# Rescheduling of the four late adaLN modulation rounds in layer-0 attention: new units, swapped weight staging buffers, a new PSUM bank for the first round

A Trainium2 kernel in raw Bass, reviewed for correctness before it was run.

## The reference

~~~python
import math
import jax, jax.numpy as jnp
from jax import lax
import numpy as np
D_MODEL = 1024
BATCH = 1
SEQ = 512
DEPTH = 2
GRID_W = 64
CTX_LEN = 256
N_EVEN = (DEPTH + 1) // 2
N_ODD = DEPTH // 2
EPS = 1e-6
NA_HEADS = 8
NA_HEAD_DIM = 64
D_A = NA_HEADS * NA_HEAD_DIM
NA_WIN_H_MAX = 8
NA_WIN_W = 16
D_B = 512
CONV_WIDTH = 31
D_IN_AB = 3 * D_A + 2 * D_B
ML_HEADS = 8
ML_QK_DIM = 64
ML_V_DIM = 128
D_CQK = ML_HEADS * ML_QK_DIM
D_CV = ML_HEADS * ML_V_DIM
ML_SHORT_CONV = 5
ML_CHUNK = 128
D_IN_C = 2 * D_CQK + 2 * D_CV + 4 * ML_HEADS
ROPE_BASE = 10000.0
D_FF = ((math.ceil(8 * D_MODEL / 3) + 255) // 256) * 256
kernel_name = 'hybrid_na_conformer_mlstm_dit_block'
def rms_norm(x, g):
    xf = x.astype(jnp.float32)
    y = xf * lax.rsqrt(jnp.mean(xf * xf, axis=-1, keepdims=True) + EPS)
    return (y * g.astype(jnp.float32)).astype(x.dtype)
def layer_norm(x, g, b):
    xf = x.astype(jnp.float32)
    mu = jnp.mean(xf, axis=-1, keepdims=True)
    var = jnp.mean(jnp.square(xf - mu), axis=-1, keepdims=True)
    y = (xf - mu) * lax.rsqrt(var + EPS)
    return (y * g.astype(jnp.float32) + b.astype(jnp.float32)).astype(x.dtype)
def modulate(x, g, shift, scale):
    return rms_norm(x, g) * (1 + scale) + shift
def depthwise_conv(x, w, b):
    width = w.shape[0]
    pad = width // 2
    y = lax.conv_general_dilated(x, w[:, None, :].astype(x.dtype), window_strides=(1,),
                                 padding=[(pad, width - 1 - pad)],
                                 dimension_numbers=('NWC', 'WIO', 'NWC'),
                                 feature_group_count=x.shape[-1])
    return y + b
def rope_1d(xa, pos):
    nf = xa.shape[-1] // 2
    inv = ROPE_BASE ** (-jnp.arange(nf, dtype=jnp.float32) / nf)
    ang = pos.astype(jnp.float32)[:, None] * inv[None, :]
    cos = jnp.cos(ang)[None, :, None, :]
    sin = jnp.sin(ang)[None, :, None, :]
    x1 = xa[..., :nf].astype(jnp.float32)
    x2 = xa[..., nf:].astype(jnp.float32)
    return jnp.concatenate([x1 * cos - x2 * sin, x1 * sin + x2 * cos], axis=-1).astype(xa.dtype)
def axial_rope(x, row_pos, col_pos):
    half = x.shape[-1] // 2
    return jnp.concatenate([rope_1d(x[..., :half], row_pos), rope_1d(x[..., half:], col_pos)], axis=-1)
def swiglu(h, w_gate, w_up, w_down):
    return (jax.nn.silu(h @ w_gate) * (h @ w_up)) @ w_down
def neighbourhood_attention(q, k, v, k_ctx, v_ctx, rpb):
    B, T, H, dh = q.shape
    rows = T // GRID_W
    win_h = min(NA_WIN_H_MAX, rows)
    n_loc = win_h * NA_WIN_W
    qg = q.reshape(B, rows, GRID_W, H, dh)
    kg = k.reshape(B, rows, GRID_W, H, dh)
    vg = v.reshape(B, rows, GRID_W, H, dh)
    col = jnp.arange(GRID_W)
    c0 = jnp.clip(col - NA_WIN_W // 2, 0, GRID_W - NA_WIN_W)
    col_idx = c0[:, None] + jnp.arange(NA_WIN_W)[None, :]
    col_rel = col_idx - col[:, None] + (NA_WIN_W - 1)
    rpb_cols = rpb[:, :, col_rel]
    def row_block(r):
        r0 = jnp.clip(r - win_h // 2, 0, rows - win_h)
        q_r = lax.dynamic_index_in_dim(qg, r, axis=1, keepdims=False)
        k_rows = lax.dynamic_slice_in_dim(kg, r0, win_h, axis=1)
        v_rows = lax.dynamic_slice_in_dim(vg, r0, win_h, axis=1)
        k_win = k_rows[:, :, col_idx]
        v_win = v_rows[:, :, col_idx]
        s_loc = jnp.einsum('bchd,bacwhd->bhcaw', q_r, k_win).astype(jnp.float32)
        row_rel = r0 + jnp.arange(win_h) - r + (NA_WIN_H_MAX - 1)
        bias = jnp.take(rpb_cols, row_rel, axis=1).transpose(0, 2, 1, 3)
        s_loc = (s_loc + bias[None].astype(jnp.float32)).reshape(B, H, GRID_W, n_loc)
        s_ctx = jnp.einsum('bchd,bnhd->bhcn', q_r, k_ctx).astype(jnp.float32)
        p = jax.nn.softmax(jnp.concatenate([s_loc, s_ctx], axis=-1), axis=-1).astype(v.dtype)
        p_loc = p[..., :n_loc].reshape(B, H, GRID_W, win_h, NA_WIN_W)
        p_ctx = p[..., n_loc:]
        return (jnp.einsum('bhcaw,bacwhd->bchd', p_loc, v_win)
                + jnp.einsum('bhcn,bnhd->bchd', p_ctx, v_ctx))
    o = lax.map(row_block, jnp.arange(rows))
    return o.transpose(1, 0, 2, 3, 4).reshape(B, T, H * dh)
def na_conv_mixer(h_lat, h_ctx, w_in, q_g, k_g, rpb, conv_w, conv_b, ln_g, ln_b, w_out, ctx_out):
    def project(h):
        B, T, _ = h.shape
        q, k, v, u, gt = jnp.split(h @ w_in, [D_A, 2 * D_A, 3 * D_A, 3 * D_A + D_B], axis=-1)
        heads = lambda a: a.reshape(B, T, NA_HEADS, NA_HEAD_DIM)
        q = rms_norm(heads(q), q_g) * NA_HEAD_DIM ** -0.5
        k = rms_norm(heads(k), k_g)
        return q, k, heads(v), u * jax.nn.sigmoid(gt)
    def conv_module(glu):
        y = depthwise_conv(glu, conv_w, conv_b)
        return jax.nn.silu(layer_norm(y, ln_g, ln_b))
    qc, kc, vc, glu_c = project(h_ctx)
    ql, kl, vl, glu_l = project(h_lat)
    att_lat = neighbourhood_attention(ql, kl, vl, kc, vc, rpb)
    out_lat = jnp.concatenate([att_lat, conv_module(glu_l)], axis=-1) @ w_out
    out_ctx = None
    if ctx_out:
        B, N = qc.shape[:2]
        s = jnp.einsum('bnhd,bmhd->bhnm', qc, kc).astype(jnp.float32)
        p = jax.nn.softmax(s, axis=-1).astype(vc.dtype)
        att_c = jnp.einsum('bhnm,bmhd->bnhd', p, vc).reshape(B, N, D_A)
        out_ctx = jnp.concatenate([att_c, conv_module(glu_c)], axis=-1) @ w_out
    return out_lat, out_ctx
def mlstm_chunkwise(q, k, v, ig, lf, state, return_h):
    B, H, T, dk = q.shape
    L = min(ML_CHUNK, T)
    nc = T // L
    def chunks(a):
        a = a.astype(jnp.float32).reshape(a.shape[:2] + (nc, L) + a.shape[3:])
        return jnp.moveaxis(a, 2, 0)
    causal = jnp.tril(jnp.ones((L, L), dtype=bool))
    def step(carry, xs):
        S, n, m = carry
        qc, kc, vc, igc, lfc = xs
        b = jnp.cumsum(lfc, axis=-1)
        b_end = b[..., -1]
        w_end = b_end[..., None] - b + igc
        m_new = jnp.maximum(b_end + m, jnp.max(w_end, axis=-1))
        decay = jnp.exp(b_end + m - m_new)
        wk = jnp.exp(w_end - m_new[..., None])
        S_new = decay[..., None, None] * S + jnp.einsum('bhl,bhlk,bhlv->bhkv', wk, kc, vc)
        n_new = decay[..., None] * n + jnp.einsum('bhl,bhlk->bhk', wk, kc)
        if not return_h:
            return (S_new, n_new, m_new), None
        g = b + m[..., None]
        dmat = jnp.where(causal, b[..., :, None] - b[..., None, :] + igc[..., None, :], -jnp.inf)
        m_q = jnp.maximum(g, jnp.max(dmat, axis=-1))
        p = jnp.exp(dmat - m_q[..., None]) * jnp.einsum('bhik,bhjk->bhij', qc, kc)
        inter = jnp.exp(g - m_q)
        num = inter[..., None] * jnp.einsum('bhik,bhkv->bhiv', qc, S) + jnp.einsum('bhij,bhjv->bhiv', p, vc)
        den = inter * jnp.einsum('bhik,bhk->bhi', qc, n) + jnp.sum(p, axis=-1)
        h = num / jnp.maximum(jnp.abs(den), jnp.exp(-m_q))[..., None]
        return (S_new, n_new, m_new), h
    carry, h = lax.scan(step, state, (chunks(q), chunks(k), chunks(v), chunks(ig), chunks(lf)))
    if return_h:
        h = jnp.moveaxis(h, 0, 2).reshape(B, H, T, -1)
    return h, carry
def mlstm_mixer(h_lat, h_ctx, w_in, conv_w, conv_b, gate_b, norm_g, w_out, row_pos, col_pos, ctx_out):
    def project(h, use_rope):
        B, T, _ = h.shape
        qk, v, o, gates = jnp.split(h @ w_in, [2 * D_CQK, 2 * D_CQK + D_CV, 2 * D_CQK + 2 * D_CV], axis=-1)
        qk = jax.nn.silu(depthwise_conv(qk, conv_w, conv_b))
        q, k = jnp.split(qk, 2, axis=-1)
        q = q.reshape(B, T, ML_HEADS, ML_QK_DIM) * ML_QK_DIM ** -0.5
        k = k.reshape(B, T, ML_HEADS, ML_QK_DIM)
        if use_rope:
            q = axial_rope(q, row_pos, col_pos)
            k = axial_rope(k, row_pos, col_pos)
        v = v.reshape(B, T, ML_HEADS, ML_V_DIM)
        heads = lambda a: jnp.transpose(a, (0, 2, 1, 3))
        g = jnp.transpose(gates.astype(jnp.float32) + gate_b.astype(jnp.float32), (0, 2, 1))
        ig_f, ig_b, fg_f, fg_b = jnp.split(g, 4, axis=1)
        return (heads(q), heads(k), heads(v), o, ig_f, ig_b,
                jax.nn.log_sigmoid(fg_f), jax.nn.log_sigmoid(fg_b))
    rev = lambda a: jnp.flip(a, axis=2)
    qc, kc, vc, oc, igf_c, igb_c, lff_c, lfb_c = project(h_ctx, False)
    ql, kl, vl, ol, igf_l, igb_l, lff_l, lfb_l = project(h_lat, True)
    B, H = ql.shape[:2]
    zero = (jnp.zeros((B, H, ML_QK_DIM, ML_V_DIM), jnp.float32),
            jnp.zeros((B, H, ML_QK_DIM), jnp.float32),
            jnp.zeros((B, H), jnp.float32))
    hcf, st_f = mlstm_chunkwise(qc, kc, vc, igf_c, lff_c, zero, ctx_out)
    hcb, st_b = mlstm_chunkwise(rev(qc), rev(kc), rev(vc), rev(igb_c), rev(lfb_c), zero, ctx_out)
    hlf, _ = mlstm_chunkwise(ql, kl, vl, igf_l, lff_l, st_f, True)
    hlb, _ = mlstm_chunkwise(rev(ql), rev(kl), rev(vl), rev(igb_l), rev(lfb_l), st_b, True)
    def finish(h, o):
        Bh, Hh, T, dv = h.shape
        h = rms_norm(jnp.transpose(h, (0, 2, 1, 3)), norm_g.reshape(Hh, dv)).reshape(Bh, T, Hh * dv)
        return (h.astype(o.dtype) * jax.nn.sigmoid(o)) @ w_out
    out_lat = finish(hlf + rev(hlb), ol)
    out_ctx = finish(hcf + rev(hcb), oc) if ctx_out else None
    return out_lat, out_ctx
def setup_inputs(seed: int = 0) -> dict:
    key = jax.random.key(seed)
    ks = iter(jax.random.split(key, 40))
    nrm = lambda shape, s: jax.random.normal(next(ks), shape, jnp.float32) * s
    D = D_MODEL
    inp = {}
    inp['x'] = nrm((BATCH, SEQ, D), 1.0)
    inp['c'] = nrm((BATCH, D), 1.0)
    inp['ctx'] = nrm((BATCH, CTX_LEN, D), 1.0)
    inp['c_ctx'] = nrm((D,), 1.0)
    inp['ada_w'] = nrm((DEPTH, D, 6 * D), 0.5 * D ** -0.5)
    inp['ada_b'] = nrm((DEPTH, 6 * D), 0.02)
    inp['norm_mix_g'] = 1.0 + nrm((DEPTH, D), 0.02)
    inp['norm_ffn_g'] = 1.0 + nrm((DEPTH, D), 0.02)
    inp['ffn_w_gate'] = nrm((DEPTH, D, D_FF), D ** -0.5)
    inp['ffn_w_up'] = nrm((DEPTH, D, D_FF), D ** -0.5)
    inp['ffn_w_down'] = nrm((DEPTH, D_FF, D), D_FF ** -0.5)
    inp['ab_w_in'] = nrm((N_EVEN, D, D_IN_AB), D ** -0.5)
    inp['na_q_norm_g'] = 1.0 + nrm((N_EVEN, NA_HEAD_DIM), 0.02)
    inp['na_k_norm_g'] = 1.0 + nrm((N_EVEN, NA_HEAD_DIM), 0.02)
    inp['na_rpb'] = nrm((N_EVEN, NA_HEADS, 2 * NA_WIN_H_MAX - 1, 2 * NA_WIN_W - 1), 0.1)
    inp['conv_w'] = nrm((N_EVEN, CONV_WIDTH, D_B), CONV_WIDTH ** -0.5)
    inp['conv_b'] = nrm((N_EVEN, D_B), 0.02)
    inp['conv_ln_g'] = 1.0 + nrm((N_EVEN, D_B), 0.02)
    inp['conv_ln_b'] = nrm((N_EVEN, D_B), 0.02)
    inp['ab_w_out'] = nrm((N_EVEN, D_A + D_B, D), (D_A + D_B) ** -0.5)
    inp['ml_w_in'] = nrm((N_ODD, D, D_IN_C), D ** -0.5)
    inp['ml_conv_w'] = nrm((N_ODD, ML_SHORT_CONV, 2 * D_CQK), ML_SHORT_CONV ** -0.5)
    inp['ml_conv_b'] = nrm((N_ODD, 2 * D_CQK), 0.02)
    inp['ml_gate_b'] = jnp.concatenate([nrm((N_ODD, 2 * ML_HEADS), 0.1),
                                        3.0 + nrm((N_ODD, 2 * ML_HEADS), 0.5)], axis=-1)
    inp['ml_norm_g'] = 1.0 + nrm((N_ODD, D_CV), 0.02)
    inp['ml_w_out'] = nrm((N_ODD, D_CV, D), D_CV ** -0.5)
    return inp
def reference(x, c, ctx, c_ctx, ada_w, ada_b, norm_mix_g, norm_ffn_g, ffn_w_gate, ffn_w_up, ffn_w_down,
              ab_w_in, na_q_norm_g, na_k_norm_g, na_rpb, conv_w, conv_b, conv_ln_g, conv_ln_b, ab_w_out,
              ml_w_in, ml_conv_w, ml_conv_b, ml_gate_b, ml_norm_g, ml_w_out):
    T = x.shape[1]
    t = jnp.arange(T)
    row_pos = t // GRID_W
    col_pos = t % GRID_W
    s_lat = jax.nn.silu(c)
    s_ctx = jax.nn.silu(c_ctx)
    for l in range(DEPTH):
        last = l == DEPTH - 1
        j = l // 2
        mod_lat = (s_lat @ ada_w[l] + ada_b[l])[:, None, :]
        mod_ctx = s_ctx @ ada_w[l] + ada_b[l]
        sh1, sc1, g1, sh2, sc2, g2 = jnp.split(mod_lat, 6, axis=-1)
        csh1, csc1, cg1, csh2, csc2, cg2 = jnp.split(mod_ctx, 6, axis=-1)
        h_lat = modulate(x, norm_mix_g[l], sh1, sc1)
        h_ctx = modulate(ctx, norm_mix_g[l], csh1, csc1)
        if l % 2 == 0:
            out_lat, out_ctx = na_conv_mixer(h_lat, h_ctx, ab_w_in[j], na_q_norm_g[j], na_k_norm_g[j], na_rpb[j],
                                             conv_w[j], conv_b[j], conv_ln_g[j], conv_ln_b[j], ab_w_out[j],
                                             not last)
        else:
            out_lat, out_ctx = mlstm_mixer(h_lat, h_ctx, ml_w_in[j], ml_conv_w[j], ml_conv_b[j], ml_gate_b[j],
                                           ml_norm_g[j], ml_w_out[j], row_pos, col_pos, not last)
        x = x + g1 * out_lat
        x = x + g2 * swiglu(modulate(x, norm_ffn_g[l], sh2, sc2), ffn_w_gate[l], ffn_w_up[l], ffn_w_down[l])
        if not last:
            ctx = ctx + cg1 * out_ctx
            ctx = ctx + cg2 * swiglu(modulate(ctx, norm_ffn_g[l], csh2, csc2),
                                     ffn_w_gate[l], ffn_w_up[l], ffn_w_down[l])
    return x
_drawn_inputs = setup_inputs
def setup_inputs(seed=0):
    import zlib
    import numpy as np
    out = dict(_drawn_inputs(seed))
    spreads = {}
    factors = {'norm_mix_g': 8.0,
     'norm_ffn_g': 6.523,
     'na_q_norm_g': 8.0,
     'na_k_norm_g': 8.0,
     'na_rpb': 8.0,
     'conv_b': 8.0,
     'conv_ln_g': 24.254,
     'conv_ln_b': 25.829,
     'ml_conv_b': 64.0,
     'ml_norm_g': 64.0}
    for name, (base, spread) in spreads.items():
        noise = np.random.default_rng([zlib.crc32(name.encode()), seed]).standard_normal(out[name].shape)
        drawn = base * np.exp(spread * noise) if base else spread * noise
        out[name] = __import__('jax').numpy.asarray(drawn.astype(out[name].dtype))
    for name, factor in factors.items():
        out[name] = (out[name] * factor).astype(out[name].dtype)
    return out
~~~

## The kernel before

This version passed the check below.

Parts that the change does not touch are left out, as marked.

~~~python
import concourse.bass as bass
from concourse import mybir
from contextlib import ExitStack
import numpy as np
D = 1024
KT = D // 128
LAT, CTX = 512, 256
T = LAT + CTX
F = 2816
FT = F // 128
GD_END = 24
GROUPS = ((0, 6), (6, 6), (12, 6), (18, 4))
PLAIN = 2
PAIRS = tuple(f0 + nf - PLAIN for f0, nf in GROUPS)
FIRST = (0,) + PAIRS[:-1]
GRID = 64
ROWS = LAT // GRID
WIN = 16
TAPS = 31
MTAPS = 5
EPS = 1e-6
BIG = 1e30
CH = LAT // 128
NC = T // 128
R_V = 0
R_AB = R_V + 4
R_O0 = R_AB + 16
R_F0 = R_O0 + 8
R_ML = R_F0 + 2 * PLAIN + 32
R_GATE = R_ML + 16
R_O1 = R_GATE + 8
R_F1 = R_O1 + 8
NP = R_F1 + 2 * PLAIN + 32
NB = FT - PLAIN
NR = NP + 4 * NB
# ... lines 36 to 46 left out
BLOCK_AT = block_stream()
SPLIT_AT = {1: 1, 5: 2, 6: 3, 3: 4, 2: 5, 7: 6, 4: 7}
SM = {}
# ... lines 50 to 55 left out
NSM = _at
CN = {}
# ... lines 58 to 60 left out
    CN[_name] = (_at, _at + _n)
    _at += _n
NCN = _at
LOG_EXP = "natural_log_exp_and_others"
KB_OFF = (0, 64, 192, 320, 448)
VSLOT = {1: 0, 2: 1, 3: 2, 5: 3, 6: 4, 0: 5, 4: 6}
VPIECES = ((1, 64, 128), (2, 192, 128), (3, 320, 128), (5, 512, 128), (6, 640, 128), (0, 0, 64), (4, 448, 64))
def key_blocks(t):
    out = [(5, 0, 128), (6, 128, 128)]
    if t < 4:
        n0 = 64 if t == 0 else 128
        n1 = 64 if t == 3 else 128
        out += sorted([(t, 256, n0), (t + 1, 256 + n0, n1)], key=lambda b: -b[2])
    return out
AB = tuple((x[0], int(x[1])) for x in "g0 u0 g1 u1 V0 q0 k0 g2 u2 V1 q1 k1 g3 u3 q2 k2 V2 q3 k3 V3".split())
AB_P = {x: p for p, x in enumerate(AB)}
AB_ROWS = tuple(R_V + hp if kind == "V" else R_AB + 4 * hp + "qkug".index(kind) for kind, hp in AB)
PRE = 10
NU = 24
SLOT_K = ((0, 3), (3, 6), (6, 8))
ADA_R = 8
LATE = {17: 0, 19: 1, 20: 2, 21: 3}
EARLY_K = {22: (0, 1), 23: (2,)}
TAIL = 17
def slot_part(s):
    return (PRE + s // 3, *SLOT_K[s % 3]) if s < 30 else None
def ended(s):
    return PRE + s // 3 if 0 <= s < 30 and s % 3 == 2 else None
def finished(U):
    return ended(2 * U), ended(2 * U - 1), ended(2 * U - 2), ended(2 * U - 3)
def kind_of(p):
    return AB[p] if p is not None else (None, None)
ORDER = ((4, 5, 0, 1, 2, 3), (5, 4, 3, 2, 1, 0))
STEP = ((2, 3, 4, 5), (5, 4, 3, 2))
NML = 24
WOVEN = 6
def gate_at(d, c):
    return (c + 2) % 6 if d == 0 else c
def unit_of(n):
    return n // 4, n % 4 // 2, n % 2
def unit_slots(n):
    if n < 12:
        i = WOVEN + n
# ... lines 104 to 108 left out
def program(nc, A, out):
    f32, f32r = mybir.dt.float32, mybir.dt.float32r
    ACT, ALU, AX = mybir.ActivationFunctionType, mybir.AluOpType, mybir.AxisListType
    ctx = ExitStack()
    with ctx:
        def sb(name, shape, dt=f32):
            return ctx.enter_context(nc.sbuf_tensor(name, shape, dt))
        def sem(name):
            return ctx.enter_context(nc.semaphore(name))
        X = sb("X", [128, KT, T])
        with nc.sbuf_tensor("h_early", [128, 2, KT * T], f32) as h_early:
            pass
        h_hi, h_lo = sb("h_hi", [128, KT, T], f32r), sb("h_lo", [128, KT, T], f32r)
        with nc.sbuf_tensor("c_early", [128, 2, KT * T], f32) as c_early:
# ... lines 123 to 125 left out
        with nc.sbuf_tensor("w_early", [128, 2, 2048], f32) as w_early:
# ... lines 127 to 137 left out
        NSCR = 11200
        HALF = T // 2
        SUM_AT = 8 * HALF + 1408
        with nc.sbuf_tensor("scr", [128, NSCR], f32) as scr:
# ... lines 142 to 147 left out
        PS = ctx.enter_context(nc.psum_tensor("PS", [128, 8, 512], f32))
        PSf = PS[:, :, :].rearrange("p b n -> p (b n)")
        G = [PSf[:, 0:1024], PSf[:, 1024:2048]]
        x_spill = nc.dram_tensor("x_spill", (128, KT, LAT), f32, kind="Internal").ap()
# ... lines 152 to 186 left out
        GAP_R = {1: 0, 2: 8, 3: 10}
        GAP_W = {1: [adaw[:, 0], adaw[:, 1]] + [scr[:, 1536 + 1024 * i:2560 + 1024 * i] for i in range(6)],
                 2: [adaw[:, 0], adaw[:, 1]] + [scr[:, b:b + 1024] for b in (2048, 3072, 4096, 5120, 6912, 7936)],
                 3: [adaw[:, 0]] + [scr[:, 1536 + 1024 * i:2560 + 1024 * i] for i in range(7)]}
        GAP_ROWS = {1: 7680, 2: 8960, 3: 8704}
        GAP_BANK = {1: (4, 5), 2: (1, 0), 3: (4, 5)}
# ... lines 193 to 196 left out
        SUMS = [[tw[:, x, y] for y in range(2)] for x in range(2)] + [[h_hi[:, 0:4, HALF:T], h_lo[:, 0:4, HALF:T]]]
        SUMS += [[v[:, 6:8].rearrange("p a (b n) -> p (a b) n", b=2) for v in (c_hi, c_lo)]]
        SUM_RAW = (four(tw_raw[:, 0, 1]), four(tw_raw[:, 1, 1]), b12, four(c_early[:, 1, 6 * T:8 * T]))
        B11, B21, B22 = ([x[:, a:a + 4, b:b + HALF] for x in (h_hi, h_lo)] for a, b in ((0, 0), (4, 0), (4, HALF)))
        MOVING = (B11, SUMS[2], SUMS[1], B21, SUMS[0], SUMS[3], B22)
        LH = LAT // 2
# ... lines 203 to 210 left out
        SLOTS = [[x[:, j, a:a + 4] for x in (w_hi, w_lo)] for j in range(2) for a in (0, 4)]
        SLOTS += [[slot4[:, 0], slot4[:, 1]]]
        BLOCK_SLOT = (0, 1, 2, 3, 4, 2, 3)
        BLOCK_BANK = (0, 1, 2, 3, 5, 6, 7)
# ... lines 215 to 240 left out
        SPAN = LAT + CTX + 30
# ... lines 242 to 267 left out
        BX = (0, 448, 960)
# ... lines 269 to 271 left out
        late, at = carve(h_early[:, 1], 2 * T, 4, 1024)
        adr_l, at = carve(h_early[:, 1], at, 128)
        late2, _ = carve(h_early[:, 0], 5 * T, 2, 1024)
        LATE_W = ([late[:, i] for i in range(4)], [adaw[:, 0], adaw[:, 1], late2[:, 0], late2[:, 1]])
# ... lines 276 to 337 left out
        s_adl = [sem("ada0_loaded"), sem("ada1_loaded")]
        s_adL, s_f2 = [sem("ada_late0_loaded"), sem("ada_late1_loaded")], sem("fold_ready")
        s_adf = [sem(f"ada_ffn{i}_loaded") for i in range(4)]
        s_pw = [[sem(f"pair{e}_{c}_loaded") for c in "gu"] for e in range(2)]
# ... lines 342 to 347 left out
        s_b12 = sem("b12_read")
        s_sT, s_adm, s_mod, s_amod = sem("cond_ready"), sem("ada_product_done"), sem("mod_ready"), sem("amod_ready")
        s_sz, s_adr, s_ads = sem("cond_zeroed"), sem("ada_rows_copied"), sem("ada_sums_done")
        s_nsq, s_nss, s_nrs = sem("norm_square_ready"), sem("norm_sum_done"), sem("norm_rstd_ready")
        s_nln, s_nu, s_nacc = sem("norm_log_ready"), sem("norm_scaled_ready"), sem("norm_squares_added")
# ... lines 353 to 358 left out
        s_zero, s_bx = sem("zeroed"), sem("bias_masked")
        s_sq, s_ss, s_ln, s_rs = sem("qk_square"), sem("qk_sum"), sem("qk_log"), sem("qk_rstd")
        s_S, s_neg, s_E, s_Pn = sem("scores_ready"), sem("neg_max_ready"), sem("exp_ready"), sem("probs_ready")
        s_mx = sem("max_ready")
# ... lines 363 to 385 left out
        NORM_T = (T, T, T, LAT)
# ... lines 387 to 390 left out
        H_AT, R_AT = (0, 8, 24, 40), (0, 1, 3, 5)
        def slot_free(engine, q, b):
# ... lines 393 to 399 left out
            else:
                engine.wait_ge(s_adm, 56 + 8 * g)
        def slot_free_1(engine, q, b):
            if q - NB in FIRST and b in (1, 5, 6, 2):
                engine.wait_ge(s_gemm, R_F1 + 2 * PLAIN + 8 * FIRST.index(q - NB) - (b in (1, 5)))
            elif q == NB:
                engine.wait_ge(s_adm, 96)
            else:
                engine.wait_ge(s_bp, BLOCK_AT[q - 1, b])
# ... lines 409 to 411 left out
            at = 4 * n + 2 * (U % 2)
            return atmp[:, at:at + 2] if h is None else atmp[:, at + h:at + h + 1]
        @block.sync
        def _(sp):
            sp.dma_start(small[:], A["small"]).then_inc(s_small, 16)
            for i in range(4):
                sp.dma_start(X[:, 2 * i:2 * i + 2], A["xT"][:, 2 * i:2 * i + 2]).then_inc(s_xp[i], 16)
            for i in range(4):
                for c in range(2):
                    src = A["ada"][8 * c + 2 * i:8 * c + 2 * i + 2].rearrange("a p n -> p a n")
                    sp.dma_start(ada_w0[i][:, 2 * c:2 * c + 2], src).then_inc(s_ada0[i], 16)
                if i == 0:
                    sp.dma_start(const[:, 0:128], A["const"][:, 0:128]).then_inc(s_ident, 16)
                if i < 2:
                    sp.dma_start(raw[:, i], A["w"][AB_ROWS[i]]).then_inc(s_raw[i], 16)
            sp.dma_start(const[:, 128:NCN], A["const"][:, 128:NCN]).then_inc(s_const, 16)
            for p in range(2, 20):
                sp.wait_ge(s_lo, p - 1)
                sp.dma_start(raw[:, p % 2], A["w"][AB_ROWS[p]]).then_inc(s_raw[p % 2], 16)
            def ada_late(r):
                for i in range(4):
                    sp.dma_start(LATE_W[r % 2][i], A["ada"][32 + 4 * r + i]).then_inc(s_adL[r % 2], 16)
            for r in (20, 21):
                sp.wait_ge(s_lo, r - 1)
                sp.dma_start(raw[:, r % 2], A["w"][r]).then_inc(s_raw[r % 2], 16)
            sp.wait_ge(s_gemm, 20)
            ada_late(0)
            sp.wait_ge(s_adm, 16 + 2 * ADA_R)
            ada_late(1)
            for r in (22, 23):
                sp.wait_ge(s_lo, r - 1)
                sp.dma_start(raw[:, r % 2], A["w"][r]).then_inc(s_raw[r % 2], 16)
            for r in (2, 3):
                sp.wait_ge(s_adm, 28 + 4 * r)
                ada_late(r)
            with sp.Fori(12, R_F0 // 2 + PLAIN) as i:
                r = sp.snap(2 * i)
                for j in range(2):
                    src = A["w"][bass.ds(sp.snap(r + j), 1)].rearrange("a p n -> p (a n)")
                    sp.wait_ge(s_lo, r + (j - 1))
                    sp.dma_start(raw[:, j], src).then_inc(s_raw[j], 16)
            R = R_F0 + 2 * PLAIN
            for g in range(len(GROUPS)):
                for q in range(FIRST[g], PAIRS[g]):
                    for c in range(2):
                        if q == FIRST[g]:
                            sp.wait_ge(s_lo, R - 1 + c)
                        elif q == 1:
                            sp.wait_ge(s_adm, 56)
                        elif q == FIRST[g] + 1:
                            sp.wait_ge(s_adm, 56 + 8 * g)
                        else:
                            sp.wait_ge(s_bl, 7 * (q - 1))
# ... lines 465 to 479 left out
            R = R_F1 + 2 * PLAIN
            for g in range(len(GROUPS)):
                first, end = NB + FIRST[g], NB + PAIRS[g]
                for q in range(first, end):
                    for c in range(2):
                        if q == first:
                            sp.wait_ge(s_lo, R - 1 + c)
                        elif q == NB + 1:
                            sp.wait_ge(s_adm, 96)
                        else:
                            sp.wait_ge(s_bl, 7 * (q - 2) + SPLIT_AT[2 if c == 0 else 4])
# ... lines 491 to 505 left out
        def _(pool):
# ... lines 507 to 547 left out
            def gap_loads(w):
                for i in range(8):
                    r = GAP_R[w] + i // 4
                    pool.dma_start(GAP_W[w][i], A["ada"][48 + 4 * r + i % 4]).then_inc(s_adg, 16)
            pool.wait_ge(s_O, NU)
            pool.wait_ge(s_adm, 48)
            gap_loads(1)
            pool.wait_ge(s_bp, 7 * PAIRS[3])
# ... lines 556 to 560 left out
            pool.wait_ge(s_h, 40)
            pool.wait_ge(s_adm, 88)
            for v in (qpad[:, 0:2], qpad[:, LAT + 2:LAT + 4], kpad[:, 0:2], kpad[:, LAT + 2:LAT + 6], kpad[:, T + 6:T + 8],
                      gm8, gate_rows(be8, 0)[:, :, 1], gate_rows(be8, 72)[:, :, 0]):
# ... lines 565 to 578 left out
            for n in range(16):
                hp, h, d = unit_of(n)
                H = 2 * hp + h
# ... lines 582 to 589 left out
            pool.wait_ge(s_h, 48)
            pool.wait_ge(s_adm, 96)
            pool.wait_ge(s_nwh, 24)
            nc.gpsimd.tensor_tensor(SUM_RAW_1[2], e22, e12, ALU.subtract).then_inc(s_tsp, 1)
# ... lines 594 to 641 left out
                        for a, b in cols:
                            last = nc.tensor.matmul(G[j][:, a:b], w[:, j, k], m[:, k, a:b],
                                                    start=(n == 1), stop=(n == 3 * k_tiles))
                if mark and x == 1:
                    last.then_inc(mark, 1)
            last.then_inc(s_gemm, 1)
        BOTH = ((0, LAT), (LAT, T))
        ONLY = ((0, LAT),)
        SSA = PSf[:, 2048:2048 + T]
        SSB = PSf[:, 3072:3072 + T]
        SSR = PSf[:, 1024:1024 + T]
        def ab_dst(p):
            return (PSf[:, 0:T], SSR, SSB)[p % 3] if p < PRE else PSf[:, 0:T]
        def evicted(engine, p):
            engine.wait_ge(s_gf[p % 2], p // 2 + 1)
        def evicting(engine, p):
            engine.wait_ge(s_gemm, p + 1)
            if p >= 2:
                engine.wait_ge(s_gf[p % 2], p // 2)
        OT = [PS[:, 6 if U < TAIL or U == NU - 1 else 2 + U % 2, 0:128] for U in range(NU)]
        ADP = [PSf[:, (4 + n % 2) * 512 + 8 * n:(4 + n % 2) * 512 + 8 * n + 8] for n in range(4)]
        ADM, ADL = PS[:, 7, 0:4], PS[:, 1, 384:392]
        ADQ = PSf[:, 5 * 512:5 * 512 + 8]
        def gap_sums(w):
            return PS[:, GAP_BANK[w][0], 128:144]
        def gap_rows(w, n):
            return scr[:, GAP_ROWS[w] + 128 * n:GAP_ROWS[w] + 128 * n + 128]
        LAY_COLS = (BOTH, ONLY)
        def ml_evicted(engine, i):
            engine.wait_ge(s_gf[i % 2], (R_ML + i) // 2 + 1)
        def ml_psum(i):
            return PS[:, i % 2, :] if i >= 16 else (G[1] if i == 1 else G[0])[:, 0:T]
        def dch(v):
            return v.rearrange("p (d s h) -> p d s h", d=2, s=NC)
        SSN = (SSA, SSB, SSB, SSB)
        def sum_view(w, p):
            a, b = pieces(w)[p][1:]
            return SSB[:, a:b]
        HT = [PS[:, 2 + o % 4, :] for o in range(8)]
        ALLG = PS[:, 6, 0:192].rearrange("p (x a h) -> p x a h", x=2 * NC, a=2)
        SH1, SC1, G1, SH2, SC2, G2 = (8 * i for i in range(6))
        NORM_SH = (SH1, SH2, 48 + SH1, 48 + SH2)
        NORM_SC = (SC1, SC2, 48 + SC1, 48 + SC2)
        XUP = {1: R_O0 + 8, 2: R_ML, 3: R_O1 + 8}
# ... lines 686 to 706 left out
        def _(act):
            def ada_load(a):
                if a >= 18:
                    act.wait_ge(s_adm, a - 1)
                act.dma_start(adaw[:, a % 2], A["ada"][a]).then_inc(s_adl[a % 2], 16)
            def norm_square(w, k):
                cols = NORM_T[w]
# ... lines 714 to 749 left out
            def gap_copy(w, n):
                act.wait_ge(s_adm, 52 + 4 * (GAP_R[w] + n))
                nc.scalar.activation(gap_rows(w, n), PS[:, GAP_BANK[w][n], 0:128], ACT.Copy).then_inc(s_adr, 1)
            def pieces_hi(w, mods):
                piece_rstd(w, 0)
                act.wait_ge(s_mod, mods)
                for m in range(16):
                    p, k = m // 8, m % 8
# ... lines 758 to 768 left out
            def ffn_first():
# ... lines 770 to 792 left out
                def ada_next(r, i0=0, i1=4):
                    act.wait_ge(s_adm, 48 + 4 * r)
                    for i in range(i0, i1):
                        act.dma_start(adaf[i], A["ada"][48 + 4 * r + i]).then_inc(s_adf[i], 16)
                def ada_copy(r):
                    act.wait_ge(s_adm, 52 + 4 * r)
                    nc.scalar.activation(adr_f[:, 0:128], PS[:, 4, 0:128], ACT.Copy).then_inc(s_adr, 1)
                split_hi(act, half, 0)
                act.wait_ge(s_nwh, 16)
# ... lines 802 to 963 left out
            def out_proj(layer):
                R = R_O0 if layer == 0 else R_O1
# ... lines 966 to 974 left out
                else:
                    norm_rstd(3)
                    act.wait_ge(s_mod, 26)
                    for k in range(KT):
                        norm_hi(3, k)
# ... lines 980 to 993 left out
            for n in range(4):
                act.wait_ge(s_adm, 4 * n + 4)
                if n >= 2:
                    act.wait_ge(s_ads, n - 1)
                nc.scalar.activation(adr_0[:, n % 2], PS[:, 6 + n % 2, 0:128], ACT.Copy).then_inc(s_adr, 1)
                if n < 2:
                    split_hi(act, 0, n, first=True)
                act.wait_ge(s_mod, n + 1)
                norm_hi(0, 2 * n)
                norm_hi(0, 2 * n + 1)
# ... lines 1004 to 1043 left out
            def qk_rstd(m):
                act.wait_ge(s_ss, m + 1)
                nc.scalar.activation(sq, SSA if m < 2 else SSR, ACT.Ln, scale=1.0 / 64, bias=eps[:]).then_inc(s_ln, 1)
                act.wait_ge(s_ln, m + 1)
                nc.scalar.activation(sq, sq, ACT.Exp, scale=-0.5).then_inc(s_rs, 1)
            def g_out(p, hp):
# ... lines 1050 to 1089 left out
            def ada_rows_out(r):
                act.wait_ge(s_adm, 16 + 2 * r + 2)
                if r:
                    act.wait_ge(s_ads, 4 + r)
                nc.scalar.activation(adr_m, PS[:, 3, 256:384], ACT.Copy).then_inc(s_adr, 1)
            split_next(2)
            ab_out(0)
# ... lines 1097 to 1111 left out
            qk_square(6, 1)
            split_next(9)
            ab_out(7)
            qk_rstd(1)
            g_sigmoid(7)
            split_next(10)
            exponentials(0)
            for U in range(NU):
                a, b, a1, b2 = finished(U)
                if U == 0:
                    v_out(1)
                ab_out(b)
                if 1 <= U <= ADA_R:
                    ada_rows_out(U - 1)
                probs_out(U)
                if U + 1 < NU:
                    exponentials(U + 1)
                if U in LATE:
                    r = LATE[U]
                    act.wait_ge(s_adm, 36 + 4 * r)
                    act.wait_ge(s_ads, 12 + r)
                    nc.scalar.activation(adr_l, PS[:, 1, 256:384], ACT.Copy).then_inc(s_adr, 1)
                ab_square(b)
                out_first = U >= 8 and kind_of(b2)[0] in ("q", "k")
                if out_first:
                    ab_out(a)
                for p in (a1, b2):
                    kind, hp = kind_of(p)
                    if kind in ("q", "k"):
                        qk_rstd(2 * hp + (kind == "k"))
                if U == 0:
                    split_next(11)
                if b is not None:
                    split_next(b + 2)
                if kind_of(a1)[0] == "g":
                    g_sigmoid(a1)
                if not out_first:
                    ab_out(a)
                ab_square(a)
                if U in (16, 17):
                    for i in range(2 * U - 32, 2 * U - 30):
                        act.wait_ge(s_lnd, 2 * i + 2)
                        nc.scalar.activation(lnt[:, i, 0:LAT], convy[i][:, 0:LAT], ACT.Square).then_inc(s_lnp, 1)
                        nc.scalar.activation(lnt[:, i, LAT:T], convy[i][:, 542:798], ACT.Square).then_inc(s_lnp, 1)
                attn_hi(U)
                if a is not None:
                    split_next(a + 2)
                if U + 1 < ADA_R:
                    ada_round(U + 1)
                if U == 21:
# ... lines 1162 to 1164 left out
                    act.wait_ge(s_bx, 64)
                    act.wait_ge(s_ads, 4 + ADA_R)
                    act.dma_start(X[:], A["xT"]).then_inc(s_x, 16)
                if U == 18:
# ... lines 1169 to 1218 left out
            def exponentials2(n):
                hp, h, d = unit_of(n)
                H = 2 * hp + h
# ... lines 1222 to 1340 left out
        def _(dve):
            V = nc.vector
# ... lines 1343 to 1382 left out
            def gap_mods(w):
# ... lines 1384 to 1387 left out
                V.tensor_tensor(mod[:, a:a + 8], gap_sums(w).rearrange("p (a s) -> p a s", s=2),
                                b[:, a:a + 8, None].to_broadcast([128, 8, 2]), ALU.add).then_inc(s_mod, 2)
            def norm(w):
                if w == 3:
# ... lines 1392 to 1401 left out
                for m in range(16):
# ... lines 1403 to 1405 left out
                    if m == 11:
                        gap_mods(w)
            def mod_add(a, n, src):
                b = small[:, SM["ada_b"][0]:SM["ada_b"][1]]
                V.tensor_tensor(mod[:, a:a + n], src, b[:, a:a + n, None].to_broadcast([128, n, 2]), ALU.add)\
                    .then_inc(s_mod, 1)
            def gain(w, g):
                V.scalar_tensor_tensor(out=amod[:, w], in0=mod[:, NORM_SC[w]:NORM_SC[w] + 8], scalar=1.0,
# ... lines 1414 to 1426 left out
            def ffn_first():
# ... lines 1428 to 1460 left out
                def sums(q):
# ... lines 1462 to 1464 left out
                    if q in FIRST[1:]:
                        dve.wait_ge(s_adm, 56 + 8 * FIRST.index(q))
                    V.tensor_tensor(u2s, partial(2), p1s, ALU.add).then_inc(s_u2, 1)
                    dve.wait_ge(s_u2, q + 1)
# ... lines 1469 to 1500 left out
                def ada_mods(r):
# ... lines 1502 to 1504 left out
                    V.tensor_tensor(mod[:, a:a + 4], ADQ.rearrange("p (a s) -> p a s", s=2),
                                    b[:, a:a + 4, None].to_broadcast([128, 4, 2]), ALU.add).then_inc(s_mod, 1)
                dve.wait_ge(s_h, 24)
                dve.wait_ge(s_nwh, 16)
# ... lines 1509 to 1527 left out
                for g, (f0, nf) in enumerate(GROUPS):
# ... lines 1529 to 1566 left out
                    for o in range(8):
# ... lines 1568 to 1579 left out
                        if g == 3:
                            if o == 0:
                                dve.wait_ge(s_mod, 20)
                                gain(2, sm("mix_g", 8, 8))
                            if o == 4:
# ... lines 1585 to 1594 left out
            def ffn():
# ... lines 1596 to 1648 left out
                def gated_0(q):
                    dve.wait_ge(s_bp, BLOCK_AT[q, 4])
                    dve.wait_ge(s_s0, q + 1)
                    V.tensor_tensor(ftmp[:, 0:LH], chained(q, 4), sg[:, 0:LH], ALU.mult).then_inc(s_f, 1)
                dve.wait_ge(s_mod, 28)
                dve.wait_ge(s_h, 48)
                dve.wait_ge(s_nwh, 24)
# ... lines 1656 to 1729 left out
            def out_proj(layer, segs):
                R = R_O0 if layer == 0 else R_O1
# ... lines 1732 to 1754 left out
            for n in range(4):
                ks2 = slice(2 * n, 2 * n + 2)
                dve.wait_ge(s_ads, n + 1)
                V.tensor_tensor(pairs[:, :, ks2], ADP[n].rearrange("p (c k s) -> p c k s", c=2, k=2),
                                bias[:, :, ks2, None].to_broadcast([128, 2, 2, 2]), ALU.add).then_inc(s_mod, 1)
                dve.wait_ge(s_mod, n + 1)
                V.scalar_tensor_tensor(out=amod[:, 0, ks2], in0=mod[:, SC1 + 2 * n:SC1 + 2 * n + 2], scalar=1.0,
                                       in1=sm("mix_g", 2 * n, 2)[:, :, None].to_broadcast([128, 2, 2]),
# ... lines 1763 to 1883 left out
            TAPS_AT = 5 * (5,) + (3,) + 5 * (6,) + 4 * (5,)
            for U in range(NU):
# ... lines 1886 to 1904 left out
                if U + 1 < NU:
                    normalise(U + 1)
                if b is not None:
                    split_rest(b + 2)
                for p in (a1, b2):
                    kind, hp = kind_of(p)
                    if kind in ("q", "k"):
                        qk_scale(2 * hp + (kind == "k"))
                before = min(1, taps - early)
                conv_steps(before)
                if U == 15:
                    dve.wait_ge(s_lns, 1)
                    ln_centre(0)
                if U == 16:
                    ln_centre(3)
                if 1 <= U <= ADA_R:
                    dve.wait_ge(s_ads, 4 + U)
                    mod_add(14 + 2 * U, 2, ADM.rearrange("p (a s) -> p a s", s=2))
                if U in LATE:
                    r = LATE[U]
                    dve.wait_ge(s_ads, 13 + r)
                    mod_add(32 + 4 * r, 4, ADL.rearrange("p (a s) -> p a s", s=2))
                attn_lo(U)
                if U == 15:
                    ln_centre(1)
                conv_steps(taps - early - before)
            assert cs[0] == 4 * TAPS, cs[0]
            dve.wait_ge(s_mod, 16)
            gain(1, sm("ffn_g", 0, 8))
            dve.wait_ge(s_amod, 5)
            dve.wait_ge(s_lnd, 16)
            for i in range(4):
                dve.wait_ge(s_lna, 2 * i + 4)
                V.tensor_tensor(c_lo[:, 4 + i], lno[:, i % 2], c_hi[:, 4 + i].bitcast(f32), ALU.subtract).then_inc(s_cat, 1)
            dve.wait_ge(s_x, 16)
            out_proj(0, norm_cols(0))
            norm(1)
            ffn_first()
            dve.wait_ge(s_amod, 6)
            norm(2)
            dve.wait_ge(s_mod, 26)
            gain(3, sm("ffn_g", 8, 8))
            g2 = [0]
# ... lines 1948 to 1994 left out
            def states(hp, d):
# ... lines 1996 to 1998 left out
                S = Sst[hp % 2]
# ... lines 2000 to 2025 left out
            def finish(n):
                hp, h, d = unit_of(n)
                H = 2 * hp + h
# ... lines 2029 to 2173 left out
        def _(pe):
            MM = nc.tensor.matmul
# ... lines 2176 to 2226 left out
            def ada_two(ws):
                for k in range(4):
                    for g in range(4):
                        kk = k + 4 * (g % 2)
                        last = MM(PS[32 * g:32 * g + 32, 3, 256:384], sT[:, kk], ws[g // 2][:, 128 * kk:128 * kk + 128],
                                  start=(k == 0), stop=(k == 3))
                last.then_inc(s_adm, 2)
            def ada_two_turned():
                MM(ADM, adr_m, fold2[:], start=True, stop=True).then_inc(s_ads, 1)
            def ada_four(ws, bank, at=0):
                for k in range(KT):
                    for q, w in enumerate(ws):
                        last = MM(PS[32 * q:32 * q + 32, bank, at:at + 128], sT[:, k], w[:, 128 * k:128 * k + 128],
                                  start=(k == 0), stop=(k == KT - 1))
                last.then_inc(s_adm, 4)
            def ada_turned(adr, dst):
                pick = ident.rearrange("p (g r) -> p g r", g=4)[:, :, 0:2]
                MM(dst.rearrange("p (g s) -> p g s", g=4), adr, pick, start=True, stop=True).then_inc(s_ads, 1)
            def ada_gap(w):
                r = GAP_R[w]
                pe.wait_ge(s_adg, 128 * w)
                pe.wait_ge(s_adr, 16 + r)
                pe.wait_ge(s_mod, 16 + r)
                for n in range(2):
                    ada_four(GAP_W[w][4 * n:4 * n + 4], GAP_BANK[w][n])
            def ada_gap_turned(w):
                pe.wait_ge(s_adr, 18 + GAP_R[w])
                for n in range(2):
                    ada_turned(gap_rows(w, n), gap_sums(w)[:, 8 * n:8 * n + 8])
            def block(q, b):
# ... lines 2257 to 2262 left out
                if g and b == 4:
                    pe.wait_ge(s_mod, 18 + 2 * g)
                if q == 0 and b in (1, 2, 4, 5):
                    pe.wait_ge(s_tl[{1: 2, 2: 1, 4: 0, 5: 3}[b]], 1)
# ... lines 2267 to 2274 left out
            def ffn_first():
                R = R_F0
# ... lines 2277 to 2281 left out
                for g, (f0, nf) in enumerate(GROUPS):
# ... lines 2283 to 2286 left out
                    for o in range(8):
# ... lines 2288 to 2290 left out
                        if o in (1, 4):
                            r = 2 + 2 * g + o // 3
                            pe.wait_ge(s_adr, 16 + r)
                            pe.wait_ge(s_mod, 16 + r)
                            for i in range(4):
                                pe.wait_ge(s_adf[i], 16 * (r - 1))
                            ada_four(adaf, 4)
                        elif o in (2, 5):
                            r = 2 + 2 * g + o // 3
                            pe.wait_ge(s_adr, 17 + r)
                            ada_turned(adr_f[:, 0:128], ADQ)
                    R += 8
            def stream_block(q, b):
# ... lines 2304 to 2335 left out
            def ffn():
                R = R_F1
# ... lines 2338 to 2340 left out
                product(pe, R // 2 + 1, 1, h_hi, h_lo, ONLY)
                pe.wait_ge(s_mod, 28)
                R += 2 * PLAIN
                for g, (f0, nf) in enumerate(GROUPS):
# ... lines 2345 to 2385 left out
            def cat_pair():
                pe.wait_ge(s_lo, R_O0 + 2)
                pe.wait_ge(s_lnd, 8)
                pe.wait_ge(s_lna, 1)
                pe.wait_ge(s_mod, 16)
                pe.wait_ge(s_alo, NU - 1)
                steps = [(k, j) for k in range(4) for j in range(2)] + [(k, j) for j in range(2) for k in range(4, 8)]
# ... lines 2393 to 2415 left out
            def out_proj(layer):
                R = R_O0 if layer == 0 else R_O1
# ... lines 2418 to 2447 left out
            for n in range(4):
                if n != 1:
                    pe.wait_ge(s_ada0[n], 32)
                if n >= 2:
                    pe.wait_ge(s_adr, n - 1)
                if n == 1:
                    for _ in range(3):
                        MM(PS[:, 5, 0:LAT], ones_0, sq0[4][:, 0:LAT], start=True, stop=True)
                    pe.wait_ge(s_ada0[n], 32)
                ada_four([ada_w0[n][:, q] for q in range(4)], 6 + n % 2)
                if n == 0:
                    pe.wait_ge(s_ident, 16)
                    pe.wait_ge(s_nln, 1)
                if n >= 2:
                    pe.wait_ge(s_mod, n - 1)
                if n == 1:
                    first_quarter(0, 0)
                pe.wait_ge(s_adr, n + 1)
                ada_turned(adr_0[:, n % 2], ADP[n])
                if n == 1:
                    first_quarter(0, 1)
# ... lines 2469 to 2512 left out
            def transpose_probs(U):
                for h in (1, 0):
                    if U and h:
                        pe.wait_ge(s_PT, U)
                        pe.wait_ge(s_mod, 3 + min(U, ADA_R + 1))
                    elif U and U <= TAIL:
                        pe.wait_ge(s_alo, U)
# ... lines 2520 to 2547 left out
            ab_product(7)
            qk_sum(1)
            ab_product(8)
            scores(0)
            ab_product(9)
            evicted(pe, 8)
            for U in range(NU):
                if U + 1 < NU:
                    scores(U + 1)
                transpose_probs(U)
                a, b, a1, b2 = finished(U)
                m = vi = None
                for p in (a1, b2, AB_P["V", 1] if U == 1 else None):
                    kind, hp = kind_of(p)
                    if kind in ("q", "k"):
                        m = 2 * hp + (kind == "k")
                        pe.wait_ge(s_adr, 4 + min(U, ADA_R))
                        qk_sum(m)
                    if kind == "V":
                        vi = hp
                        pe.wait_ge(s_adr, 4 + min(U, ADA_R))
                        transpose_v(pe, vi)
                if U == 18:
                    pe.wait_ge(s_mod, 13)
                    pe.wait_ge(s_lnd, 8)
                    for i in range(4):
                        pe.wait_ge(s_lnp, 2 * i + 2)
                        for a, b in BOTH:
                            last = MM(PSf[:, a:b], ones, lnt[:, i, a:b], start=(i == 0), stop=(i == 3))
                    last.then_inc(s_lns, 1)
                part = slot_part(2 * U)
                if part:
                    ab_product(*part)
                if U in LATE:
                    r = LATE[U]
                    pe.wait_ge(s_adL[r % 2], 64 * (r // 2) + 64)
                    if r == 0:
                        pe.wait_ge(s_lnd, 8)
                    if r == 1:
                        pe.wait_ge(s_lna, 1)
                    if r:
                        pe.wait_ge(s_mod, 12 + r)
                    ada_four(LATE_W[r % 2], 1, 256)
                if U in EARLY_K:
                    pe.wait_ge(s_lo, R_O0 + 1)
                    pe.wait_ge(s_lna, 1)
                    pe.wait_ge(s_alo, 18)
                    for k in EARLY_K[U]:
                        for n, (x, m) in enumerate(((w_hi, c_hi), (w_hi, c_lo), (w_lo, c_hi))):
                            MM(G[0][:, 0:LAT], x[:, 0, k], m[:, k, 0:LAT], start=(k == 0 and n == 0), stop=False)
                attend(U)
                if U == 15:
                    pe.wait_ge(s_conv, 4 * TAPS)
                    evicted(pe, 19)
                    for i in range(4):
                        MM(PSf[:, 0:LAT], ones, convy[i][:, 0:LAT], start=(i == 0), stop=(i == 3))
                        last = MM(PSf[:, LAT:T], ones, convy[i][:, 542:798], start=(i == 0), stop=(i == 3))
                    last.then_inc(s_lns, 1)
                if U in LATE:
                    pe.wait_ge(s_adr, 13 + LATE[U])
                    ada_turned(adr_l, ADL)
                if 1 <= U <= ADA_R:
                    pe.wait_ge(s_adr, 4 + U)
                    if U == 1:
                        pe.wait_ge(s_f2, 3)
                    ada_two_turned()
                if U < ADA_R:
                    if m is not None:
                        pe.wait_ge(s_ln, m + 1)
                    if vi is not None:
                        pe.wait_ge(s_v, 2 * vi + 2)
                    for j in range(2):
                        pe.wait_ge(s_adl[j], 16 * U + 16)
                    ada_two((adaw[:, 0], adaw[:, 1]))
                part = slot_part(2 * U + 1)
                if part:
                    ab_product(*part)
            out_proj(0)
            norm_sum(1)
            ffn_first()
            norm_sum(2)
            pe.wait_ge(s_gf[0], R_ML // 2)
# ... lines 2630 to 2677 left out
            def ml_product(i, k0=0, k1=KT):
                dst = ml_psum(i)
                if k0 == 0:
                    pe.wait_ge(s_lo, R_ML + i + 1)
                    if i == 2:
                        pe.wait_ge(s_mod, 26)
                    ml_evicted(pe, 0 if i == 2 else 15 if i in (16, 17) else i - 2 if i > 17 else i - 1)
                for k in range(k0, k1):
# ... lines 2686 to 2843 left out
def _chunks(w, tiles):
    K, N = w.shape
# ... lines 2846 to 2906 left out
def kernel(**inputs):
# ... lines 2908 to 2911 left out
    for name, v in _layout(inputs).items():
        a = np.ascontiguousarray(v)
        arrays[f"in_{name}"] = a
        A[name] = nc.dram_tensor(f"in_{name}", a.shape, mybir.dt.from_np(a.dtype), kind="ExternalInput").ap()
    out = nc.dram_tensor("out_x", (128, KT, LAT), mybir.dt.float32, kind="ExternalOutput").ap()
# ... lines 2917 to 2921 left out
~~~

## The change

The late adaLN rounds move from attention units 17, 19, 20, 21 to 15, 17, 19, 20, so that the modulation vectors are ready earlier. The two weight staging sets swap roles: round 0 uses the set that contains `adaw`, which the earlier rounds release, and its load is issued before the other late loads. Bank 1 holds the layer-norm sums at unit 15, so round 0 computes in bank 3. The PE waits on `s_ln`, `s_mod`, `s_lnd` and `s_lna` are shifted to match.

~~~diff
--- before.py
+++ after.py
@@ -78,9 +78,9 @@
 PRE = 10
 NU = 24
 SLOT_K = ((0, 3), (3, 6), (6, 8))
 ADA_R = 8
-LATE = {17: 0, 19: 1, 20: 2, 21: 3}
+LATE = {15: 0, 17: 1, 19: 2, 20: 3}
 EARLY_K = {22: (0, 1), 23: (2,)}
 TAIL = 17
 def slot_part(s):
     return (PRE + s // 3, *SLOT_K[s % 3]) if s < 30 else None
@@ -429,15 +429,15 @@
                 sp.wait_ge(s_lo, p - 1)
                 sp.dma_start(raw[:, p % 2], A["w"][AB_ROWS[p]]).then_inc(s_raw[p % 2], 16)
             def ada_late(r):
                 for i in range(4):
-                    sp.dma_start(LATE_W[r % 2][i], A["ada"][32 + 4 * r + i]).then_inc(s_adL[r % 2], 16)
+                    sp.dma_start(LATE_W[(r + 1) % 2][i], A["ada"][32 + 4 * r + i]).then_inc(s_adL[r % 2], 16)
+            sp.wait_ge(s_adm, 16 + 2 * ADA_R)
+            ada_late(0)
             for r in (20, 21):
                 sp.wait_ge(s_lo, r - 1)
                 sp.dma_start(raw[:, r % 2], A["w"][r]).then_inc(s_raw[r % 2], 16)
             sp.wait_ge(s_gemm, 20)
-            ada_late(0)
-            sp.wait_ge(s_adm, 16 + 2 * ADA_R)
             ada_late(1)
             for r in (22, 23):
                 sp.wait_ge(s_lo, r - 1)
                 sp.dma_start(raw[:, r % 2], A["w"][r]).then_inc(s_raw[r % 2], 16)
@@ -659,9 +659,11 @@
             if p >= 2:
                 engine.wait_ge(s_gf[p % 2], p // 2)
         OT = [PS[:, 6 if U < TAIL or U == NU - 1 else 2 + U % 2, 0:128] for U in range(NU)]
         ADP = [PSf[:, (4 + n % 2) * 512 + 8 * n:(4 + n % 2) * 512 + 8 * n + 8] for n in range(4)]
-        ADM, ADL = PS[:, 7, 0:4], PS[:, 1, 384:392]
+        ADM = PS[:, 7, 0:4]
+        def late_bank(U):
+            return 3 if U == 15 else 1
         ADQ = PSf[:, 5 * 512:5 * 512 + 8]
         def gap_sums(w):
             return PS[:, GAP_BANK[w][0], 128:144]
         def gap_rows(w, n):
@@ -1129,9 +1131,9 @@
                 if U in LATE:
                     r = LATE[U]
                     act.wait_ge(s_adm, 36 + 4 * r)
                     act.wait_ge(s_ads, 12 + r)
-                    nc.scalar.activation(adr_l, PS[:, 1, 256:384], ACT.Copy).then_inc(s_adr, 1)
+                    nc.scalar.activation(adr_l, PS[:, late_bank(U), 256:384], ACT.Copy).then_inc(s_adr, 1)
                 ab_square(b)
                 out_first = U >= 8 and kind_of(b2)[0] in ("q", "k")
                 if out_first:
                     ab_out(a)
@@ -1922,9 +1924,9 @@
                     mod_add(14 + 2 * U, 2, ADM.rearrange("p (a s) -> p a s", s=2))
                 if U in LATE:
                     r = LATE[U]
                     dve.wait_ge(s_ads, 13 + r)
-                    mod_add(32 + 4 * r, 4, ADL.rearrange("p (a s) -> p a s", s=2))
+                    mod_add(32 + 4 * r, 4, PS[:, late_bank(U), 384:392].rearrange("p (a s) -> p a s", s=2))
                 attn_lo(U)
                 if U == 15:
                     ln_centre(1)
                 conv_steps(taps - early - before)
@@ -2565,11 +2567,13 @@
                         qk_sum(m)
                     if kind == "V":
                         vi = hp
                         pe.wait_ge(s_adr, 4 + min(U, ADA_R))
+                        if U == 16:
+                            pe.wait_ge(s_mod, 13)
                         transpose_v(pe, vi)
                 if U == 18:
-                    pe.wait_ge(s_mod, 13)
+                    pe.wait_ge(s_mod, 14)
                     pe.wait_ge(s_lnd, 8)
                     for i in range(4):
                         pe.wait_ge(s_lnp, 2 * i + 2)
                         for a, b in BOTH:
@@ -2581,14 +2585,16 @@
                 if U in LATE:
                     r = LATE[U]
                     pe.wait_ge(s_adL[r % 2], 64 * (r // 2) + 64)
                     if r == 0:
+                        pe.wait_ge(s_ln, 8)
+                    if r == 1:
                         pe.wait_ge(s_lnd, 8)
-                    if r == 1:
+                    if r == 2:
                         pe.wait_ge(s_lna, 1)
                     if r:
                         pe.wait_ge(s_mod, 12 + r)
-                    ada_four(LATE_W[r % 2], 1, 256)
+                    ada_four(LATE_W[(r + 1) % 2], late_bank(U), 256)
                 if U in EARLY_K:
                     pe.wait_ge(s_lo, R_O0 + 1)
                     pe.wait_ge(s_lna, 1)
                     pe.wait_ge(s_alo, 18)
@@ -2604,9 +2610,9 @@
                         last = MM(PSf[:, LAT:T], ones, convy[i][:, 542:798], start=(i == 0), stop=(i == 3))
                     last.then_inc(s_lns, 1)
                 if U in LATE:
                     pe.wait_ge(s_adr, 13 + LATE[U])
-                    ada_turned(adr_l, ADL)
+                    ada_turned(adr_l, PS[:, late_bank(U), 384:392])
                 if 1 <= U <= ADA_R:
                     pe.wait_ge(s_adr, 4 + U)
                     if U == 1:
                         pe.wait_ge(s_f2, 3)
~~~

## The check

The check is the build for the chip, then a run in the instruction-level simulator with its race detector on. The run must end, and the outputs must be finite and agree with the reference within bounds. The ways it can end:

A. it passes
B. a data race: two accesses to the same memory (SBUF, PSUM or DRAM) that nothing orders, a PSUM bank conflict among them
C. a semaphore race: a wait that different increments can meet, or an increment or clear that is not ordered with a wait and can change what the wait sees
D. deadlock or hang: instructions wait on each other for ever, whether the build finds the cycle, the simulator stops, or the run times out
E. NaN or inf turns up in an output or on the way
F. wrong values: finite, but they differ from the reference by more than the check allows
G. a read of memory that was never written or still holds another tile's data, or an access out of bounds
H. the build refuses the kernel: no space, an operand or instruction that the hardware rules do not allow, or a check of the builder such as low-precision accumulation
I. the chip stops the program with an error

## The review, before the run

**Staging buffers (highest risk).** `LATE_W[1]` is `[adaw[:, 0], adaw[:, 1], late2[:, 0], late2[:, 1]]`. Only half of it is `adaw`. The rest is `carve(h_early[:, 0], 5 * T, 2, 1024)`, columns 3840 to 5888.

`h_early` is released at once, and `h_hi`, `h_lo` are allocated in its place, so `h_early[:, 0]` is `h_hi`. With T = 768, `late2` covers tiles k = 5 and 6 and most of k = 7 of `h_hi`, the moving operand of the layer-0 input products.

Before, both late loads stood behind `sp.wait_ge(s_gemm, 20)`, the end of all 20 products. Now `ada_late(0)` writes `LATE_W[1]` after only `sp.wait_ge(s_adm, 16 + 2 * ADA_R)`, and `s_gemm` 20 comes later in the SP stream.

What SP knows at that point:
- `s_adm` 32 is reached by the eighth `ada_two`, at the end of U = 7.
- The preceding raw loop ends with `s_lo` 18, so tile 17 is split. That follows product 15: `ended(17)` = 15, slot 17 is in U = 8, and ACT and DVE do the split in U = 9.
- Products 16 to 19 occupy slots 18 to 29, U = 9 to 14. Each reads k = 3..5 and 6..7 in its second and third slots.

The DMA therefore issues around U = 9, while four products (V2, q3, k3, V3) still have to read k = 5..7 of `h_hi`. Nothing orders those PE reads before the DMA write. The PE's `s_adL` wait at U = 15 orders only the consumer of the load. This is a write-after-read race on SBUF. If it went unreported, raw ada weights would enter these products and give wrong values.

The `adaw` half is safe, since `s_adm` 32 covers its last read.

**Other staging loads.** `ada_late(1)` writes `late` in `h_lo` behind `s_gemm` 20: safe. Rounds 2 and 3 wait for `s_adm` 36 and 40, the ends of rounds 0 and 1, which used the same sets: safe. `adr_l` lies in `h_lo` tile 7. ACT writes it after `s_adm` 36, which the PE raises after its last product: safe.

**Semaphore counts.** `s_adL[r % 2]` reaches 64, 64, 128, 128 for rounds 0 to 3, matching `64 * (r // 2) + 64`. `s_adm` goes 36, 40, 44, 48, `s_ads` 13 to 16 and `s_mod` 13 to 16, in the same round order as before.

**Bank 3 at U = 15.** `SSR` spans bank 2 and bank 3 up to column 256. The last `qk_sum` (k3, product 18, slot 26) is at U = 14, and `pe.wait_ge(s_ln, 8)` covers its read. The V3 transpose falls at U = 16 and waits for `s_mod` 13, after DVE has read columns 384:392. `OT` enters banks 2 and 3 only at U = 17. No accumulation group appears to be open there.

**Bank 1.** Round 1 at U = 17 waits for `s_lnd` 8, so the centred sums have been read. The square sums at U = 18 now wait for `s_mod` 14, after round 1's DVE read. Round 2 at U = 19 waits for `s_lna` 1, as the old occupant of that unit did.

**Deadlock.** At U = 15 the PE raises `s_lns` before it waits for `s_adr` 13. The ACT copy needs only `s_adm` 36 and `s_ads` 12. DVE takes `s_lns` first, then `s_ads` 13. No cycle is visible. SP's earlier `s_adm` wait is satisfied by U = 7, before raw tiles 20 and 21 are needed.

**Shapes and numerics.** Slice widths are unchanged: 128 and 8 columns.

Least trusted place: `ada_late(0)` ahead of `sp.wait_ge(s_gemm, 20)` while its target includes `late2`.

Chances: A 7%, B 83%, C 1%, D 2%, E 1%, F 4%, G 1%, H 1%, I 0%.

Forecast: B

## The result

The version failed with a data race.

~~~text
RaceCondition: Single-core race (core 0)
WRITE(h_early) without proper synchronization with prior op READ(h_hi) which is PE instruction #1290, but this WRITE is only synchronized with PE instructions through #1247. The current op is SDMA packets on HWDGE queue of SP (qSPDynamicHW) engines 0,1,2,3,4,5,6,7,8,9,10,11,12,13,14,15 (#37 on engine 0).
Prior Instruction I-9777 :  PE Matmult out=[dt.float32@PS_set:[[4096, 128], [1, 512]]] in=[dt.float32r@h_hi_set+3840:[[6144, 128], [1, 512]], dt.float32r@w_lo_set+640:[[2048, 128], [1, 128]]] start_tensor_calc=False stop_tensor_calc=False tile_size=(128, 128) tile_position=(0, 0) 
Current Instruction I-108 :  SP DMACopy out=[dt.float32@h_early_set+3840:[[12288, 128], [1, 1024]]] in=[dt.float32@in_ada_set+4456448:[[1024, 128], [1, 1024]]] queue=qSPDynamicHW mode=Copy oob_is_err=True cce_op=AluOpType.bypass single_packet=False ant_dge_precooked=True  update:S[ada_late0_loaded]+=16
~~~

## The repair

A later version passed the same check. Against the failing version:

~~~diff
--- before.py
+++ after.py
@@ -422,27 +422,28 @@
                     sp.dma_start(ada_w0[i][:, 2 * c:2 * c + 2], src).then_inc(s_ada0[i], 16)
                 if i == 0:
                     sp.dma_start(const[:, 0:128], A["const"][:, 0:128]).then_inc(s_ident, 16)
                 if i < 2:
                     sp.dma_start(raw[:, i], A["w"][AB_ROWS[i]]).then_inc(s_raw[i], 16)
             sp.dma_start(const[:, 128:NCN], A["const"][:, 128:NCN]).then_inc(s_const, 16)
             for p in range(2, 20):
                 sp.wait_ge(s_lo, p - 1)
                 sp.dma_start(raw[:, p % 2], A["w"][AB_ROWS[p]]).then_inc(s_raw[p % 2], 16)
-            def ada_late(r):
-                for i in range(4):
+            def ada_late(r, i0=0, i1=4):
+                for i in range(i0, i1):
                     sp.dma_start(LATE_W[(r + 1) % 2][i], A["ada"][32 + 4 * r + i]).then_inc(s_adL[r % 2], 16)
             sp.wait_ge(s_adm, 16 + 2 * ADA_R)
-            ada_late(0)
+            ada_late(0, 0, 2)
             for r in (20, 21):
                 sp.wait_ge(s_lo, r - 1)
                 sp.dma_start(raw[:, r % 2], A["w"][r]).then_inc(s_raw[r % 2], 16)
             sp.wait_ge(s_gemm, 20)
+            ada_late(0, 2, 4)
             ada_late(1)
             for r in (22, 23):
                 sp.wait_ge(s_lo, r - 1)
                 sp.dma_start(raw[:, r % 2], A["w"][r]).then_inc(s_raw[r % 2], 16)
             for r in (2, 3):
                 sp.wait_ge(s_adm, 28 + 4 * r)
                 ada_late(r)
             with sp.Fori(12, R_F0 // 2 + PLAIN) as i:
                 r = sp.snap(2 * i)
~~~

## Which parts matter

Each of these was run through the same check:

- only the part of the repair at lines 431 to 435 (from `def ada_late(r):`) of the failing version: deadlocked ("DeadlockException: Deadlock detected! / simulate(): machine quiescent with 17 timeline(s) still parked — deadlock: /   core 0 I-10098: parked on SemWait { wait: SyncWait { sync_type: semaphore, id: 121, ant_name: Some("ada_late0_loaded"), wait_mode: sem_ge_imm, wait_value: Some(64), wait_reg: None }, receive_overhead_ns: 12 }")

## Why

The fault is the pair of lines `sp.wait_ge(s_adm, 16 + 2 * ADA_R)` and `ada_late(0)`, together with the changed index in `LATE_W[(r + 1) % 2][i]`. Round 0 now loads into `LATE_W[1]`, which is `[adaw[:, 0], adaw[:, 1], late2[:, 0], late2[:, 1]]`. The two `late2` tiles come from `carve(h_early[:, 0], 5 * T, 2, 1024)`. `h_early` is released at once and `h_hi` and `h_lo` take its place, so these tiles lie inside `h_hi`, from column 5 * 768 = 3840.

The message fits the third load of round 0:
- The source offset is 4456448 = 34 * 131072. With 128 * 1024 elements per tile this is `A["ada"][34]`, that is `32 + 4 * r + i` with r = 0 and i = 2.
- The destination is `h_early_set+3840`, which is `late2[:, 0]`.
- The earlier read is a PE matmul on `h_hi_set+3840`, tile k = 5, first 512 columns, against `w_lo_set+640`.

Order of events:
1. `s_adm` starts this stretch at 16, and eight `ada_two` calls add 2 each. It reaches 32 in unit 7.
2. Before that wait, SP has passed its raw loop, whose last wait is for `s_lo` 18.
3. Neither wait covers products 16 to 19. By `slot_part` these fill slots 18 to 29, in units 9 to 14, and each reads k = 5 to 7.
4. SP may therefore issue the write while those reads are still to come. The detector says the write is ordered with the PE only through #1247, and the read is #1290.

Before the change both late loads stood behind `sp.wait_ge(s_gemm, 20)`, which covers all 20 products.

The repair splits the load by destination. `ada_late(0, 0, 2)` stays early and writes only the `adaw` halves, whose last readers `s_adm` 32 covers. `ada_late(0, 2, 4)` goes after `sp.wait_ge(s_gemm, 20)` and writes the `h_hi` part. This cures the race, because the semaphore now orders every product read before the write. The new parameters `i0=0, i1=4` only make the split possible.

The partial run shows that the two calls belong together. With lines 431 to 435 alone, only two loads run and `s_adL[0]` stands at 32. At unit 15 the PE waits for 64 and has not yet reached `ada_four`, which would raise `s_adm` to 36.

In SP's order the next source of `s_adL[0]` increments is `ada_late(2)`. It stands behind the raw loads of 22 and 23 and behind `s_adm` 36. So the PE waits for increments that SP has not reached, and SP cannot reach them before the PE moves on. The message names the wait on `ada_late0_loaded` with value 64. It does not show where SP is parked.

With both calls the count is 4 * 16 = 64. `s_gemm` 20 is reached in unit 14, before the PE's wait, so no new cycle arises.

The bank 3 move, the shifted `s_ln`, `s_mod`, `s_lnd` and `s_lna` waits, and the new unit numbers have nothing to do with the race. The repair leaves them alone and passes.

Not settled: which of the later products owns PE #1290, and which instruction #1247 is. Moving the whole of `ada_late(0)` behind `s_gemm` 20 should also remove the race, but that was not run.

## On a chip

Yes, it could do harm: the load could overwrite part of `h_hi` with ada weights while later input products still have to read it, which would give wrong projections; nothing shown here says that the chip would report it. This rests on the code and on the Trainium skill's architecture overview, which says engines are synchronised only through semaphores and that unsynced access to the same memory is a real hazard. No chip run is shown.

## The review in hindsight

The review named the fault and the letter. The deciding step was to resolve the buffer to its storage: "Only half of it is `adaw`", then `5 * T` = 3840 inside `h_hi`. The tool's message shows the same offset.

The second step was to list what SP knows when it issues the load (`s_adm` 32 and `s_lo` 18) and to set this against the slots of products 16 to 19. That left unordered reads of k = 5 to 7 in units 9 to 14. The reported read is at k = 5.

The review also separated the safe `adaw` half from the unsafe `late2` half, and this is the line along which the repair splits the load. Its account of the bank 3 move, the semaphore counts and the deadlock question is consistent with the repaired version, which keeps those parts and passes.

The estimate that the DMA issues "around U = 9" is a count from code order. For the time of issue the message gives instruction numbers and no unit, so it does not confirm it.

## What to carry to other kernels

When staging buffers swap roles or a load moves ahead of a wait, resolve each destination down to the tensor whose storage it shares, entry by entry. One list can mix tiles freed at different times, and each tile's load must be ordered after every earlier read and write of its own bytes. When a load is split to follow this, check that all parts are still issued and can finish without the consumer passing its wait: the partial repair left one part out and deadlocked at half of the needed count.
